# Low halves of the second set of fast FFN weight forms moved from VectorE to ScalarE and accumulating GpSimd DMAs

A Trainium2 kernel in raw Bass, reviewed for correctness before it was run.

## The reference

~~~python
import math
import jax, jax.numpy as jnp
from jax import lax
import numpy as np
D_MODEL = 1024
BATCH = 1
SEQ = 512
DEPTH = 2
N_MEM = 256
D_MIX = D_MODEL
D_DIFF = D_MIX // 2
N_DIFF_HEADS = 4
DIFF_V_DIM = D_DIFF // N_DIFF_HEADS
DIFF_QK_DIM = DIFF_V_DIM // 2
ROPE_DIM = DIFF_QK_DIM // 4
ROPE_THETA = 500000.0
D_GMLP = D_MIX - D_DIFF
N_GMLP_GROUPS = 4
GMLP_GROUP_DIM = D_GMLP // N_GMLP_GROUPS
CHUNK = 128
Q_BLOCK = 128
N_CROSS_HEADS = 4
CROSS_HEAD_DIM = D_MODEL // N_CROSS_HEADS
D_FF = ((8 * D_MODEL // 3 + 255) // 256) * 256
D_IN = 3 * D_DIFF + 2 * D_GMLP
NORM_EPS = 1e-6
NEG_INF = -1e30
kernel_name = 'hybrid_diffattn_gmlp_macaron'
def rms_norm(x, g):
    xf = x.astype(jnp.float32)
    y = xf * lax.rsqrt(jnp.mean(xf * xf, axis=-1, keepdims=True) + NORM_EPS)
    return (y * g.astype(jnp.float32)).astype(x.dtype)
def layer_norm(x, g, b):
    xf = x.astype(jnp.float32)
    mu = jnp.mean(xf, axis=-1, keepdims=True)
    xc = xf - mu
    y = xc * lax.rsqrt(jnp.mean(xc * xc, axis=-1, keepdims=True) + NORM_EPS)
    return (y * g.astype(jnp.float32) + b.astype(jnp.float32)).astype(x.dtype)
def swiglu(x, wgu, wd):
    gate, up = jnp.split(x @ wgu, 2, axis=-1)
    return (jax.nn.silu(gate) * up) @ wd
def rope_tables(positions):
    inv_freq = 1.0 / (ROPE_THETA ** (jnp.arange(0, ROPE_DIM, 2, dtype=jnp.float32) / ROPE_DIM))
    ang = positions.astype(jnp.float32)[..., None] * inv_freq
    return jnp.cos(ang), jnp.sin(ang)
def partial_rope(t, cos, sin):
    c = cos[:, :, None, None, :].astype(t.dtype)
    s = sin[:, :, None, None, :].astype(t.dtype)
    half = ROPE_DIM // 2
    t1 = t[..., :half]
    t2 = t[..., half:ROPE_DIM]
    return jnp.concatenate([t1 * c - t2 * s, t2 * c + t1 * s, t[..., ROPE_DIM:]], axis=-1)
def diff_attention(q, k, v, lam):
    b, s = q.shape[0], q.shape[1]
    nb = s // Q_BLOCK
    k1 = k[..., 0, :].transpose(0, 2, 1, 3)
    k2 = k[..., 1, :].transpose(0, 2, 1, 3)
    vh = v.transpose(0, 2, 1, 3)
    qb = (q * (DIFF_QK_DIM ** -0.5)).reshape(b, nb, Q_BLOCK, N_DIFF_HEADS, 2, DIFF_QK_DIM)
    qb = qb.transpose(1, 0, 3, 4, 2, 5)
    key_pos = jnp.arange(s)
    lam32 = lam.astype(jnp.float32)
    def one_block(args):
        qblk, start = args
        q_pos = start + jnp.arange(Q_BLOCK)
        causal = key_pos[None, :] <= q_pos[:, None]
        s1 = jnp.einsum('bhqd,bhkd->bhqk', qblk[:, :, 0], k1).astype(jnp.float32)
        s2 = jnp.einsum('bhqd,bhkd->bhqk', qblk[:, :, 1], k2).astype(jnp.float32)
        p1 = jax.nn.softmax(jnp.where(causal, s1, NEG_INF), axis=-1)
        p2 = jax.nn.softmax(jnp.where(causal, s2, NEG_INF), axis=-1)
        w = (p1 - lam32 * p2).astype(vh.dtype)
        return jnp.einsum('bhqk,bhkd->bhqd', w, vh)
    out = lax.map(one_block, (qb, jnp.arange(nb) * Q_BLOCK))
    return out.transpose(1, 0, 3, 2, 4).reshape(b, s, N_DIFF_HEADS, DIFF_V_DIM)
def chunked_spatial_gating(u, v, ws, bs, ln_g, ln_b):
    b, s = u.shape[0], u.shape[1]
    vn = layer_norm(v, ln_g, ln_b)
    vc = vn.reshape(b, s // CHUNK, CHUNK, N_GMLP_GROUPS, GMLP_GROUP_DIM)
    causal = jnp.tril(jnp.ones((CHUNK, CHUNK), dtype=bool))
    w = jnp.where(causal[None], ws, 0)
    mixed = jnp.einsum('gts,bnsgc->bntgc', w, vc) + bs.T[None, None, :, :, None]
    return (u * mixed.reshape(b, s, N_GMLP_GROUPS, GMLP_GROUP_DIM)).reshape(b, s, D_GMLP)
def cross_attention(hn, mem_n, wq, wkv, wo):
    b, s = hn.shape[0], hn.shape[1]
    m = mem_n.shape[1]
    q = (hn @ wq).reshape(b, s, N_CROSS_HEADS, CROSS_HEAD_DIM)
    kv = (mem_n @ wkv).reshape(b, m, 2, N_CROSS_HEADS, CROSS_HEAD_DIM)
    sc = jnp.einsum('bshd,bmhd->bhsm', q, kv[:, :, 0]).astype(jnp.float32) * (CROSS_HEAD_DIM ** -0.5)
    p = jax.nn.softmax(sc, axis=-1).astype(hn.dtype)
    o = jnp.einsum('bhsm,bmhd->bshd', p, kv[:, :, 1]).reshape(b, s, D_MODEL)
    return o @ wo
def setup_inputs(seed: int = 0) -> dict:
    key = jax.random.key(seed)
    ks = jax.random.split(key, 32)
    f32 = jnp.float32
    def nrm(k, shape, fan_in):
        return jax.random.normal(k, shape, f32) * (fan_in ** -0.5)
    def gain(k, shape):
        return 1.0 + 0.02 * jax.random.normal(k, shape, f32)
    L = DEPTH
    return {
        'x': jax.random.normal(ks[0], (BATCH, SEQ, D_MODEL), f32),
        'mem': jax.random.normal(ks[1], (BATCH, N_MEM, D_MODEL), f32),
        'positions': jnp.broadcast_to(jnp.arange(SEQ, dtype=jnp.int32)[None, :], (BATCH, SEQ)),
        'ffn1_norm': gain(ks[2], (L, D_MODEL)),
        'ffn1_wgu': nrm(ks[3], (L, D_MODEL, 2 * D_FF), D_MODEL),
        'ffn1_wd': nrm(ks[4], (L, D_FF, D_MODEL), D_FF),
        'mix_norm': gain(ks[5], (L, D_MODEL)),
        'w_in': nrm(ks[6], (L, D_MODEL, D_IN), D_MODEL),
        'lam_q1': 0.1 * jax.random.normal(ks[7], (L, DIFF_QK_DIM), f32),
        'lam_k1': 0.1 * jax.random.normal(ks[8], (L, DIFF_QK_DIM), f32),
        'lam_q2': 0.1 * jax.random.normal(ks[9], (L, DIFF_QK_DIM), f32),
        'lam_k2': 0.1 * jax.random.normal(ks[10], (L, DIFF_QK_DIM), f32),
        'subln': gain(ks[11], (L, DIFF_V_DIM)),
        'gmlp_ln_g': gain(ks[12], (L, N_GMLP_GROUPS, GMLP_GROUP_DIM)),
        'gmlp_ln_b': 0.02 * jax.random.normal(ks[13], (L, N_GMLP_GROUPS, GMLP_GROUP_DIM), f32),
        'gmlp_ws': nrm(ks[14], (L, N_GMLP_GROUPS, CHUNK, CHUNK), CHUNK),
        'gmlp_bs': gain(ks[15], (L, N_GMLP_GROUPS, CHUNK)),
        'w_out': nrm(ks[16], (L, D_MIX, D_MODEL), D_MIX),
        'cross_norm': gain(ks[17], (L, D_MODEL)),
        'mem_norm': gain(ks[18], (L, D_MODEL)),
        'cross_wq': nrm(ks[19], (L, D_MODEL, D_MODEL), D_MODEL),
        'cross_wkv': nrm(ks[20], (L, D_MODEL, 2 * D_MODEL), D_MODEL),
        'cross_wo': nrm(ks[21], (L, D_MODEL, D_MODEL), D_MODEL),
        'ffn2_norm': gain(ks[22], (L, D_MODEL)),
        'ffn2_wgu': nrm(ks[23], (L, D_MODEL, 2 * D_FF), D_MODEL),
        'ffn2_wd': nrm(ks[24], (L, D_FF, D_MODEL), D_FF),
        'final_norm': gain(ks[25], (D_MODEL,)),
    }
def reference(x, mem, positions, ffn1_norm, ffn1_wgu, ffn1_wd, mix_norm, w_in,
              lam_q1, lam_k1, lam_q2, lam_k2, subln, gmlp_ln_g, gmlp_ln_b, gmlp_ws,
              gmlp_bs, w_out, cross_norm, mem_norm, cross_wq, cross_wkv, cross_wo,
              ffn2_norm, ffn2_wgu, ffn2_wd, final_norm):
    b, s = x.shape[0], x.shape[1]
    cos, sin = rope_tables(positions)
    h = x
    for i in range(DEPTH):
        h = h + 0.5 * swiglu(rms_norm(h, ffn1_norm[i]), ffn1_wgu[i], ffn1_wd[i])
        hn = rms_norm(h, mix_norm[i])
        proj = hn @ w_in[i]
        q, k, v, gu, gv = jnp.split(
            proj, [D_DIFF, 2 * D_DIFF, 3 * D_DIFF, 3 * D_DIFF + D_GMLP], axis=-1)
        q = partial_rope(q.reshape(b, s, N_DIFF_HEADS, 2, DIFF_QK_DIM), cos, sin)
        k = partial_rope(k.reshape(b, s, N_DIFF_HEADS, 2, DIFF_QK_DIM), cos, sin)
        v = v.reshape(b, s, N_DIFF_HEADS, DIFF_V_DIM)
        lam_init = 0.8 - 0.6 * math.exp(-0.3 * i)
        lam = (jnp.exp(jnp.sum(lam_q1[i].astype(jnp.float32) * lam_k1[i].astype(jnp.float32)))
               - jnp.exp(jnp.sum(lam_q2[i].astype(jnp.float32) * lam_k2[i].astype(jnp.float32)))
               + lam_init)
        attn = diff_attention(q, k, v, lam)
        attn = (rms_norm(attn, subln[i]) * (1.0 - lam_init)).reshape(b, s, D_DIFF)
        gu = jax.nn.gelu(gu, approximate=False).reshape(b, s, N_GMLP_GROUPS, GMLP_GROUP_DIM)
        gv = jax.nn.gelu(gv, approximate=False).reshape(b, s, N_GMLP_GROUPS, GMLP_GROUP_DIM)
        gm = chunked_spatial_gating(gu, gv, gmlp_ws[i], gmlp_bs[i], gmlp_ln_g[i], gmlp_ln_b[i])
        h = h + jnp.concatenate([attn, gm], axis=-1) @ w_out[i]
        h = h + cross_attention(rms_norm(h, cross_norm[i]), rms_norm(mem, mem_norm[i]),
                                cross_wq[i], cross_wkv[i], cross_wo[i])
        h = h + 0.5 * swiglu(rms_norm(h, ffn2_norm[i]), ffn2_wgu[i], ffn2_wd[i])
    return rms_norm(h, final_norm)
_drawn_inputs = setup_inputs
def setup_inputs(seed=0):
    import zlib
    import numpy as np
    out = dict(_drawn_inputs(seed))
    spreads = {}
    factors = {'ffn1_norm': 4.313,
     'lam_q2': 5.189,
     'subln': 4.606,
     'gmlp_ln_g': 8.0,
     'gmlp_ln_b': 8.0,
     'gmlp_bs': 5.954,
     'cross_norm': 8.0,
     'mem_norm': 8.0,
     'ffn2_norm': 6.488,
     'final_norm': 2.816}
    for name, (base, spread) in spreads.items():
        noise = np.random.default_rng([zlib.crc32(name.encode()), seed]).standard_normal(out[name].shape)
        drawn = base * np.exp(spread * noise) if base else spread * noise
        out[name] = __import__('jax').numpy.asarray(drawn.astype(out[name].dtype))
    for name, factor in factors.items():
        out[name] = (out[name] * factor).astype(out[name].dtype)
    return out
~~~

## The kernel before

This version passed the check below.

Parts that the change does not touch are left out, as marked.

~~~python
import math
from contextlib import ExitStack
import numpy as np
import concourse.bass as bass
from concourse import mybir
P = 128
D = 1024
S = 512
M = 256
LAYERS = 2
FF = 2816
KT = D // P
ST = S // P
MT = M // P
HT = FF // P
HK = HT // 2
HEADS = 4
HALF = 8
EPS = 1e-6
QK_SCALE = 64.0 ** -0.5
CROSS_SCALE = 256.0 ** -0.5
NEG = -1e30
UP1 = 0
GV = UP1 + 20
QQ = GV + 2
KK = QQ + 2
GU = KK + 2
VV = GU + 2
CK = VV + 2
CV = CK + 4
WO = CV + 4
WQ = WO + 4
CO = WQ + 4
UP2 = CO + 4
UNITS = UP2 + 20
assert UNITS % 2 == 0
STAGES = 4
BULK = 168 * 128
G_FFN1, G_FINAL, G_MIX, G_CROSS, G_FFN2, G_MEM, G_SUBLN = 0, 16, 24, 40, 56, 72, 88
HS = S // 2
FAST = 18
WHOLE = HT - FAST
CHUNKS = 8
FFN_UNITS = 20
# ... lines 45 to 57 left out
FFN_ORDER = ffn_order()
FFN_AT = {name: n for n, name in enumerate(name for name in FFN_ORDER if name[0] != "S")}
# ... lines 60 to 74 left out
def macaron_kernel(nc, x, mem, positions, ffn1_norm, ffn1_wgu, ffn1_wd, mix_norm, w_in,
# ... lines 76 to 81 left out
    ALU = mybir.AluOpType
    ACT = mybir.ActivationFunctionType
    AX = mybir.AxisListType
    ds = bass.ds
    ctx = ExitStack()
    with ctx:
        def sem(name):
            return ctx.enter_context(nc.semaphore(name))
# ... lines 90 to 151 left out
        form_lo = sb("form_lo", [P, 2048], f32r, w_lo_at + 192)
        sraw = [sb("sraw0", [P, 2048], f32, w_hi_at + 8 * K1 + 256), sb("sraw1", [P, 2048], f32, w_lo_at + 8 * K1 + 256)]
        sums = sb("sums", [P, 4, S], f32, sumsq_at)
        G = sb("G", [P, 2, S], f32, aux_at)
        U = sb("U", [P, 2, S], f32, aux_at + 4 * K1)
# ... lines 157 to 166 left out
        Gn = sb("Gn", [P, S], f32, sh + 83 * K1)
        more_hi = sb("more_hi", [P, 2, 1536], f32r, sh + 64 * K1 + 64)
        more_lo = sb("more_lo", [P, 2, 1536], f32r, sh + 76 * K1 + 192)
        assert sh + 88 * K1 + 192 <= 229344, sh + 88 * K1
        gu = sb("gu", [P, HEADS, S], f32, sh)
# ... lines 172 to 215 left out
        FIN_BANK = (0, 2, 4, 6)
        STAT_BANK, STAT_COL = FIN_BANK[2] + 1, 3 * P
        ps = ctx.enter_context(nc.psum_tensor("ps", [P, 8, 512], f32))
# ... lines 219 to 261 left out
        s_loaded = [sem("s_loaded0"), sem("s_loaded1")]
        s_split = sem("s_split")
        first_rounded = sem("first_rounded")
        first_forms = sem("first_forms")
        second_rounded = sem("second_rounded")
        second_forms = sem("second_forms")
        first_product = sem("first_product")
        second_product = sem("second_product")
# ... lines 270 to 274 left out
        u0_read = sem("u0_read")
        x_read = sem("x_read")
        fast_silu = sem("fast_silu")
        fast_scaled = sem("fast_scaled")
        fast_prod = sem("fast_prod")
        n_gated = sem("n_gated")
        n_silu = sem("n_silu")
        n_scaled = sem("n_scaled")
        n_read = sem("n_read")
        n_done = sem("n_done")
        wn_rounded = sem("wn_rounded")
        wn_ready = sem("wn_ready")
        d_done = sem("d_done")
        d_read = sem("d_read")
        hid_rounded = sem("hid_rounded")
        hid_ready = sem("hid_ready")
        small_loaded = sem("small_loaded")
        ws_masked = sem("ws_masked")
        gelu_ready = sem("gelu_ready")
        var_ready = sem("var_ready")
        rstd_ready = sem("rstd_ready")
        vn_final = sem("vn_final")
        vn_rounded = sem("vn_rounded")
        vn_ready = sem("vn_ready")
        qk_copied = sem("qk_copied")
# ... lines 300 to 353 left out
        CHAIN = ST * 4 + 2 * ST + ST + 16 * 3 + HEADS * 2 + 1 + 2 * HEADS
# ... lines 355 to 405 left out
        def _(sp):
            def load(L, u, i, per, parts):
                assert len(parts) == 2
                sp.wait_ge(w_split, unit_no(L, u, i, per) + 1)
                for (a, k, c, src) in parts:
                    dst = raw[:, u % 2, a:a + k * c].rearrange("p (k c) -> p k c", c=c)
                    sp.dma_start(dst, src.rearrange("o (k p) c -> (o p) k c", p=P))\
                      .then_inc(w_loaded[u % 2], 16)
            def first_load():
                for n in range(4):
                    for g in range(2):
                        c = g * 1024 + n * 256
                        dst = raw[:, 0, c:c + 256].rearrange("p (k c) -> p k c", c=P)
                        src = ffn1_wgu[0, n * 256:(n + 1) * 256, g * FF:g * FF + P]
                        sp.dma_start(dst, src.rearrange("(k p) c -> p k c", p=P)).then_inc(first_loaded[n], 16)
            def load_down(L, u, tiles, half, wd):
                sp.wait_ge(w_split, unit_no(L, u) + 1)
                n = len(tiles)
                dst = raw[:, u % 2, 0:n * 512].rearrange("p (t c) -> p t c", c=512)
                for a, b in ((0, n - 1), (n - 1, n)):
                    src = wd[L, (tiles[0] + a) * P:(tiles[0] + b) * P, half * 512:(half + 1) * 512]
                    sp.dma_start(dst[:, a:b, :], src.rearrange("(t p) c -> p t c", p=P)).then_inc(w_loaded[u % 2], 16)
            def ffn_loads(L, up, wgu, wd):
                F = 2 * L + (up == UP2)
                for kind, i in FFN_ORDER:
                    if kind == "S":
                        if i < 2:
                            sp.wait_ge(w_used, used(L, up + 1))
                        else:
                            sp.wait_ge(s_split, fast_no(F, i - 2))
                        col = fast_tile(i) * P
                        for a, c in ((1024, col), (0, col + FF)):
                            sp.dma_start(sraw[i % 2][:, a:a + 1024].rearrange("p (k c) -> p k c", c=P),
                                         wgu[L, :, c:c + P].rearrange("(k p) c -> p k c", p=P)).then_inc(s_loaded[i % 2], 16)
                        continue
                    u = up + FFN_AT[kind, i]
                    if (L, u) == (0, 0):
                        first_load()
                    elif kind == "N":
                        col = i * P
                        load(L, u, 0, 2, [(0, KT, P, wgu[slice(L, L + 1), :, ds(col, P)]),
                                          (1024, KT, P, wgu[slice(L, L + 1), :, ds(col + FF, P)])])
                    else:
# ... lines 449 to 459 left out
            for t in range(ST):
                sp.dma_start(x_in[:, t, :], x[0, t * P:(t + 1) * P, :]).then_inc(x_loaded[t], 16)
            for L in range(0, LAYERS):
                ffn_loads(L, UP1, ffn1_wgu, ffn1_wd)
# ... lines 464 to 473 left out
            for n in range(2):
                for c in range(2):
                    for t in (2 * n, 2 * n + 1):
                        sp.wait_ge(fin_ready if t % 2 == 0 else fin_ready_v, 2 * n + c + 1)
                        sp.dma_start(out[0, t * P:(t + 1) * P, c * 512:(c + 1) * 512], o_sb[:, t, c * 512:(c + 1) * 512])\
                          .then_inc(out_stored, 16)
            sp.wait_ge(out_stored, 16 * ST * 2)
        @block.gpsimd
        def _(pool):
            pool.memset(ident[:, :], 0.0).then_inc(setup_pool, 1)
            pool.memset(ones[:, :], 1.0).then_inc(setup_pool, 1)
            pool.memset(rb[:, 0:3 * P], 0.0).then_inc(setup_pool, 1)
            pool.memset(m_half[:, :], -0.5).then_inc(setup_pool, 1)
            pool.wait_ge(setup_pool, 4)
            pool.affine_select(out=ident[:, :], in_=ident[:, :], compare_op=ALU.not_equal, fill=1.0,
                               base=0, pattern=[[-1, P]], channel_multiplier=1).then_inc(setup_pool, 1)
            for n, shift in enumerate((0, -64, 64)):
                last = pool.affine_select(out=rb[:, n * P:(n + 1) * P], in_=rb[:, n * P:(n + 1) * P],
                                          compare_op=ALU.is_ge, fill=NEG, base=shift, pattern=[[-1, P]],
                                          channel_multiplier=1)
            last.then_inc(setup_pool, 1)
            def clear_sum(first_sum):
                pool.memset(sumsq[:, :], 0.0).then_inc(sum_ready, 1)
            def add_square(sq_no, before, m2):
                pool.wait_ge(sq_ready, sq_no)
                pool.wait_ge(sum_ready, before)
                pool.tensor_tensor(out=sumsq[:, :], in0=sumsq[:, :], in1=tmp[:, m2, :], op=ALU.add)\
                    .then_inc(sum_ready, 1)
            def inverse_rms(n):
                pool.wait_ge(ms_ready, n)
                pool.tensor_tensor(out=rtok[:, :], in0=msq[:, :], in1=m_half[:, 0:ST], op=ALU.pow)\
                    .then_inc(r_ready, 1)
            def stage_sums(L, stage, stats_before):
                if L * 4 + stats_before > 1:
                    pool.wait_ge(stat_done, L * 4 + stats_before - 1)
                if stage in (0, 3):
                    pool.wait_ge(second_forms, fast_no(2 * L + stage // 3, FAST - 1))
                clear_sum(0)
                for m in range(KT):
                    if (L, stage, m) != (LAYERS - 1, 3, KT - 1):
                        add_square(tile_no(L, stage, m) - KT, sum_no(L, stage, m) - 1, m % 2)
            for L in range(0, LAYERS):
                inverse_rms(L * 4 + 1)
                stage_sums(L, 0, 1)
                inverse_rms(L * 4 + 2)
                pool.wait_ge(small_loaded, L * 64 + 64)
                pool.affine_select(out=wsr[:, :, :], in_=wsr[:, :, :], compare_op=ALU.is_ge, fill=0.0,
                                   base=0, pattern=[[0, HEADS], [-1, P]], channel_multiplier=1)\
                    .then_inc(ws_masked, 1)
                pool.wait_ge(var_ready, L + 1)
                pool.tensor_tensor(out=rstd[:, :, :], in0=vareps[:, :, :],
                                   in1=m_half[:, :].rearrange("p (a b) -> p a b", b=HEADS), op=ALU.pow)\
                    .then_inc(rstd_ready, 1)
                pool.wait_ge(mem_ms_ready, L + 1)
                pool.tensor_tensor(out=mss[:, 2, :], in0=mss[:, 1, :], in1=m_half[:, 0:MT], op=ALU.pow)\
                    .then_inc(mem_r_ready, 1)
                for hd in range(HEADS):
                    pool.wait_ge(oms_ready, L * 4 + hd + 1)
                    pool.tensor_tensor(out=rh[:, :], in0=msh[:, :], in1=m_half[:, 0:ST], op=ALU.pow)\
                        .then_inc(rh_powered, 1)
                    pool.wait_ge(rh_powered, L * 4 + hd + 1)
                    pool.tensor_tensor(out=rh[:, :], in0=rh[:, :], in1=rs[:, hd, 0, :], op=ALU.mult)\
                        .then_inc(rh_ready, 1)
                stage_sums(L, 1, 2)
                inverse_rms(L * 4 + 3)
                stage_sums(L, 2, 3)
                inverse_rms(L * 4 + 4)
                stage_sums(L, 3, 4)
            inverse_rms(LAYERS * 4 + 1)
        @block.scalar
        def _(act):
            def load_gains(dst, src):
                act.dma_start(dst, src).then_inc(gains_loaded, 16)
            act.dma_start(rows[G_FFN1:G_FFN1 + LAYERS * KT, :], ffn1_norm.rearrange("l (t p) -> (l t) p", p=P))\
               .then_inc(ffn1_gain_loaded, 16)
            for col, g in ((G_MIX, mix_norm), (G_CROSS, cross_norm), (G_FFN2, ffn2_norm),
                           (G_MEM, mem_norm)):
                load_gains(rows[col:col + LAYERS * KT, :], g.rearrange("l (t p) -> (l t) p", p=P))
            load_gains(rows[G_FINAL:G_FINAL + KT, :], final_norm.rearrange("(t p) -> t p", p=P))
            load_gains(rows[G_SUBLN:G_SUBLN + LAYERS, :], subln)
# ... lines 554 to 563 left out
            def round_tile(no, m, gcol):
                act.wait_ge(h_ready, no)
                act.activation(hn_hi[:, slice(m, m + 1), :], h[:, slice(m, m + 1), :], ACT.Copy,
                               scale=gains[:, slice(gcol, gcol + 1)]).then_inc(hn_rounded, 1)
            def square_tile(m, b, sum_before):
                if sum_before > 0:
# ... lines 570 to 630 left out
            def ffn(L, f, up, stage, rb_no, gain, next_gain, next_unit):
                F = 2 * L + f
# ... lines 633 to 638 left out
                def pair_scaled(k):
                    if k >= 2:
                        act.wait_ge(t_made, F * 12 + 3 * (k - 1))
                    for b in range(2):
                        last = act.activation(tb[:, k % 2, b, :], h[:, k + 4 * b, :], ACT.Copy,
                                              scale=gains[:, gain + k + 4 * b:gain + k + 4 * b + 1])
                    last.then_inc(t_scaled, 1)
                def pair_rounded(k):
# ... lines 647 to 666 left out
                def first_plain(q):
# ... lines 668 to 670 left out
                    else:
                        act.wait_ge(w_used, base + 5)
                    act.activation(form_hi[:, 0:1024], sraw[q % 2][:, 1024:2048], ACT.Copy).then_inc(first_rounded, 1)
                def first_sums(q):
                    if q:
                        act.wait_ge(first_product, step_no(F, q - 1, 3))
                    act.wait_ge(form_summed, 3 * (fast_no(F, q) - 1) + 2)
                    act.activation(form_hi[:, 1024:2048], sums[:, 2:4, :].rearrange("p a c -> p (a c)"), ACT.Copy)\
                       .then_inc(first_rounded, 1)
                def second_plain(q):
                    if q < 2:
                        act.wait_ge(n_done, F + 1)
                    else:
                        act.wait_ge(second_product, step_no(F, q - 2, 3))
                    act.activation(more_hi[:, q % 2, 1024:1536], sraw[q % 2][:, 512:1024], ACT.Copy).then_inc(second_rounded, 1)
                def second_sums(q):
                    act.wait_ge(form_summed, 3 * fast_no(F, q))
                    act.activation(more_hi[:, q % 2, 0:1024], sums[:, 0:2, :].rearrange("p a c -> p (a c)"), ACT.Copy)\
                       .then_inc(second_rounded, 1)
                def copy_y(q):
                    act.wait_ge(first_product, step_no(F, q, 1))
                    if q >= 2:
                        act.wait_ge(hid_ready, hid_no(F, fast_tile(q - 2)))
                    else:
                        act.wait_ge(t_ready, F * 4 + 4)
                    act.activation(G[:, q % 2, 0:HS], ps[:, pair(q) + 1, HS:S], ACT.Copy).then_inc(y_copied, 1)
                def copy_b(q):
                    act.wait_ge(first_product, step_no(F, q, 2))
                    if q >= 2:
                        act.wait_ge(fast_prod, fast_no(F, q - 2))
                    act.activation(U[:, q % 2, 0:HS], ps[:, pair(q), 0:HS], ACT.Copy).then_inc(b_copied, 1)
# ... lines 702 to 757 left out
                first_sums(0)
                second_plain(0)
                whole_silu(3)
                second_sums(0)
                whole_hid(3)
                down_round(1, 0)
                down_round(1, 1)
                for n in range(FAST):
# ... lines 766 to 773 left out
                    if n == 0:
                        second_plain(1)
                        second_sums(1)
                    else:
                        copy_c(n - 1)
# ... lines 779 to 793 left out
                    if n and n + 1 < FAST:
                        second_plain(n + 1)
                        second_sums(n + 1)
                final = (L, f) == (LAYERS - 1, 1)
                fast_hid(FAST - 2)
# ... lines 799 to 801 left out
                act.wait_ge(second_product, step_no(F, FAST - 2, 3))
                act.activation(more_hi[:, 0, :], raw[:, u % 2, 0:1536], ACT.Copy).then_inc(w_rounded, FFN_UNITS - 3)
                fast_silu_(FAST - 1)
                down_round(CHUNKS - 1, 1)
                fast_hid(FAST - 1)
                def round_next(n):
                    u = next_unit + n
                    act.wait_ge(w_loaded[n], 32 * (L * (UNITS // 2) + u // 2 + 1))
                    if n:
                        act.wait_ge(s_split, fast_no(F, FAST - 1))
                    else:
                        act.wait_ge(first_product, step_no(F, FAST - 1, 3))
                    act.activation(w_hi[:, n, :], raw[:, n, :], ACT.Copy).then_inc(w_rounded, 1)
                act.wait_ge(second_forms, fast_no(F, FAST - 1))
                for m in range(KT):
                    if m == 2 and not final:
# ... lines 818 to 828 left out
            for L in range(0, LAYERS):
# ... lines 830 to 845 left out
                for t in range(ST):
                    act.activation(k_tok[:, t, :], ps[:, t, :], ACT.Gelu, scale=rtok[:, t:t + 1])\
                       .then_inc(gelu_ready, 1)
                for t in range(MT):
# ... lines 850 to 902 left out
                def round_mg(half):
                    act.wait_ge(mem_turned, L * 2 + half + 1)
                    for n in range(4):
                        m = 4 * half + n
                        act.activation(mg_hi[:, m, :], ps[:, 4 + n // 2, (n % 2) * M:(n % 2 + 1) * M], ACT.Copy,
                                       scale=gains[:, slice(L * KT + G_MEM + m, L * KT + G_MEM + m + 1)]).then_inc(mg_rounded, 1)
                round_gm(0)
                round_gm(1)
# ... lines 911 to 934 left out
                def exponentials(s):
                    qb, b = s % 4, s % 2
                    N = (qb + 1) * P
# ... lines 938 to 1026 left out
            for t in (0, 2):
                for c in range(2):
                    act.activation(o_sb[:, t, c * 512:(c + 1) * 512], ps[:, FIN_BANK[t] + c, :],
                                   ACT.Copy, scale=rtok[:, t:t + 1]).then_inc(fin_ready, 1)
        @block.vector
        def _(dve):
# ... lines 1033 to 1048 left out
            def add_tile(products, m, bank, factor):
                dve.wait_ge(w_used, products)
                dve.scalar_tensor_tensor(out=h[:, slice(m, m + 1), :], in0=ps[:, bank:bank + 1, :], scalar=factor,
                                         in1=h[:, slice(m, m + 1), :], op0=ALU.mult, op1=ALU.add).then_inc(h_ready, 1)
            def low_tile(no, m, gcol):
                dve.wait_ge(hn_rounded, no)
# ... lines 1055 to 1101 left out
            dve.wait_ge(x_squared, ST)
            dve.tensor_scalar(msq[:, :], xsq[:, :], 1.0 / D, EPS, ALU.mult, ALU.add).then_inc(ms_ready, 1)
            dve.wait_ge(setup_pe, 3)
            setup(dve.tensor_copy(pos_t[:, :], ps[:, 7, LAYERS * KT:LAYERS * KT + ST]))
            dve.wait_ge(lam_loaded, 16 * 4)
            for n in range(2):
                setup(dve.tensor_tensor(out=lam_pr[:, n, :, :],
                                        in0=lam_in[:, 2 * n, :].rearrange("p (l d) -> p l d", d=64),
                                        in1=lam_in[:, 2 * n + 1, :].rearrange("p (l d) -> p l d", d=64), op=ALU.mult))
            dve.tensor_reduce(lam_s[:, :, :], lam_pr[:, :, :, :], AX.X, ALU.add).then_inc(lam_sums_ready, 1)
            split_unit(0, 1)
            def angles():
# ... lines 1114 to 1116 left out
                setup(dve.tensor_scalar(ang[:, 1, :, :], ang[:, 0, :, :], 1.0 / (2 * math.pi), None, ALU.mult))
                setup(dve.tensor_scalar(ang[:, 1, :, :], ang[:, 1, :, :], magic, None, ALU.add))
                setup(dve.tensor_scalar(ang[:, 1, :, :], ang[:, 1, :, :], -magic, None, ALU.add))
                c1 = 6.28125
                c2 = float(round((2 * math.pi - c1) * 2 ** 20) / 2 ** 20)
                c3 = 2 * math.pi - c1 - c2
                for c in (c1, c2, c3):
                    setup(dve.scalar_tensor_tensor(out=ang[:, 0, :, :], in0=ang[:, 1, :, :], scalar=-c,
                                                   in1=ang[:, 0, :, :], op0=ALU.mult, op1=ALU.add))
                setup(dve.tensor_scalar(ang[:, 1, :, :], ang[:, 0, :, :], 3.1415925, -3.1415925, ALU.min, ALU.max))
                setup(dve.tensor_scalar(ang[:, 2, :, :], ang[:, 1, :, :], -1.0, None, ALU.mult))
                setup(dve.tensor_tensor(out=ang[:, 2, :, :], in0=ang[:, 2, :, :], in1=ang[:, 1, :, :], op=ALU.max))
                dve.tensor_scalar(ang[:, 2, :, :], ang[:, 2, :, :], -1.0, math.pi / 2, ALU.mult, ALU.add)\
                   .then_inc(angles_ready, 1)
            angles()
            def head_gains():
# ... lines 1133 to 1137 left out
                for l in range(LAYERS):
                    setup(dve.tensor_scalar(neg_lam[:, l:l + 1], neg_lam[:, l:l + 1], -(0.8 - 0.6 * math.exp(-0.3 * l)),
                                            None, ALU.add))
            def ffn(L, f, up, stage, stat_no, next_gain, next_unit):
                F = 2 * L + f
                base = unit_no(L, up)
                final = (L, f) == (LAYERS - 1, 1)
                def pair_made(k):
# ... lines 1146 to 1153 left out
                    dve.wait_ge(t_made, no + 2)
                    dve.tensor_tensor(out=t[3], in0=t[1], in1=b[2], op=ALU.add).then_inc(t_made, 1)
                def pair_low(k):
                    dve.wait_ge(t_rounded, F * 4 + k + 1)
# ... lines 1158 to 1190 left out
                def gate0(q):
                    dve.wait_ge(y_copied, fast_no(F, q))
                    dve.tensor_tensor(out=G[:, q % 2, 0:HS], in0=ps[:, pair(q), 0:HS], in1=G[:, q % 2, 0:HS], op=ALU.add)\
                       .then_inc(g0_read, 1)
                def gate0_scale(q):
# ... lines 1196 to 1221 left out
                def form_sums(q):
                    dve.wait_ge(s_loaded[q % 2], 32 * (F * (FAST // 2) + q // 2 + 1))
                    if F or q:
                        dve.wait_ge(second_forms, fast_no(F, q) - 1)
                    no = 3 * (fast_no(F, q) - 1)
                    a21, a22, a11, a12 = (sraw[q % 2][:, n * 512:(n + 1) * 512] for n in range(4))
                    dve.tensor_tensor(out=sums[:, 1:3, :], in0=sraw[q % 2][:, 512:1536].rearrange("p (a c) -> p a c", c=512),
                                      in1=a21.unsqueeze(1).to_broadcast([P, 2, 512]), op=ALU.add)\
                       .then_inc(form_summed, 1)
                    dve.wait_ge(form_summed, no + 1)
                    dve.tensor_tensor(out=sums[:, 3, :], in0=sums[:, 1, :], in1=a11, op=ALU.add).then_inc(form_summed, 1)
                    dve.wait_ge(form_summed, no + 2)
                    dve.tensor_tensor(out=sums[:, 0, :], in0=sums[:, 3, :], in1=a12, op=ALU.add).then_inc(form_summed, 1)
                def first_plain(q):
                    dve.wait_ge(first_rounded, 2 * (fast_no(F, q) - 1) + 1)
                    dve.tensor_tensor(out=form_lo[:, 0:1024], in0=sraw[q % 2][:, 1024:2048],
                                      in1=form_hi[:, 0:1024].bitcast(f32), op=ALU.subtract).then_inc(first_forms, 1)
                def first_sums(q):
                    dve.wait_ge(first_rounded, 2 * fast_no(F, q))
                    dve.tensor_tensor(out=form_lo[:, 1024:2048], in0=sums[:, 2:4, :].rearrange("p a c -> p (a c)"),
                                      in1=form_hi[:, 1024:2048].bitcast(f32), op=ALU.subtract).then_inc(first_forms, 1)
                def second_plain(q):
                    dve.wait_ge(second_rounded, 2 * (fast_no(F, q) - 1) + 1)
                    dve.tensor_tensor(out=more_lo[:, q % 2, 1024:1536], in0=sraw[q % 2][:, 512:1024],
                                      in1=more_hi[:, q % 2, 1024:1536].bitcast(f32), op=ALU.subtract).then_inc(s_split, 1)
                def second_sums(q):
                    dve.wait_ge(second_rounded, 2 * fast_no(F, q))
                    dve.tensor_tensor(out=more_lo[:, q % 2, 0:1024], in0=sums[:, 0:2, :].rearrange("p a c -> p (a c)"),
                                      in1=more_hi[:, q % 2, 0:1024].bitcast(f32), op=ALU.subtract).then_inc(second_forms, 1)
                def third_split(half):
                    u = up + FFN_AT["N", 3]
                    dve.wait_ge(wn_rounded, wn_rounded_no(F, 1 + half))
                    dve.tensor_tensor(out=n3_half(n3_lo, half), in0=n3_half(raw[:, u % 2, :], half),
                                      in1=n3_half(n3_hi, half).bitcast(f32), op=ALU.subtract)\
                       .then_inc((wn_ready, w_split)[half], 1)
                def down_split(c, p):
                    u = up + FFN_AT["DA" if p < 2 else "DB", c]
                    dve.wait_ge(wn_rounded, wn_rounded_no(F, 3 + 4 * c + p))
                    dve.tensor_tensor(out=piece(wn_lo, hid_lo, c, p), in0=raw_quarter(u, p, len(chunk_tiles(c))),
                                      in1=piece(wn_hi, hid_hi, c, p).bitcast(f32), op=ALU.subtract)\
                       .then_inc((wn_ready, w_split)[p % 2], 2 if (c, p) == (CHUNKS - 1, 1) else 1)
                def add_part(c, m):
# ... lines 1264 to 1266 left out
                    dve.scalar_tensor_tensor(out=h[:, m, :], in0=ps[:, down_bank(c, m), :], scalar=0.5, in1=h[:, m, :],
                                             op0=ALU.mult, op1=ALU.add).then_inc(d_read, 1)
                def add_gap(n, gap):
                    c, ends = gap_ends(n, gap)
                    for m in ends:
                        add_part(c, m)
                def add_last(m):
                    dve.wait_ge(d_done, d_no(F, CHUNKS - 1, m))
                    dve.wait_ge(d_read, d_read_no(F, CHUNKS - 2, m))
                    dve.scalar_tensor_tensor(out=h[:, m, :], in0=ps[:, down_bank(CHUNKS - 1, m), :], scalar=0.5,
                                             in1=h[:, m, :], op0=ALU.mult, op1=ALU.add).then_inc(h_ready, 1)
                at_first = (L, f) == (0, 0)
                def first_pairs():
# ... lines 1280 to 1287 left out
                if at_first:
# ... lines 1289 to 1308 left out
                    whole_gate(2)
                    down_split(0, 3)
                    whole_scale(2)
                    whole_product(2)
                    form_sums(0)
                    whole_low(2)
                    first_plain(0)
                    add_part(0, 0)
                    first_sums(0)
                    add_part(0, 1)
                    whole_gate(3)
                    add_part(0, 2)
                    second_plain(0)
                    add_part(0, 3)
                    whole_scale(3)
                    whole_product(3)
                    add_part(0, 4)
                    second_sums(0)
                    add_part(0, 5)
                    whole_low(3)
                    add_part(0, 6)
                    down_split(1, 0)
                    add_part(0, 7)
                    down_split(1, 1)
                else:
                    slot_low(3, "N", 2, 0, 2048)
                    dve.wait_ge(rb_ready, L * 3 + (1 if f == 0 else 3))
                    whole_gate(0)
                    third_split(0)
                    whole_scale(0)
# ... lines 1339 to 1349 left out
                    pair_low(2)
                    pair_low(3)
                    down_split(0, 2)
                    whole_gate(2)
                    down_split(0, 3)
                    whole_scale(2)
                    whole_product(2)
                    form_sums(0)
                    whole_low(2)
                    first_plain(0)
                    first_sums(0)
                    whole_gate(3)
                    second_plain(0)
                    whole_scale(3)
                    add_part(0, 0)
                    whole_product(3)
                    add_part(0, 1)
                    second_sums(0)
                    add_part(0, 2)
                    whole_low(3)
                    add_part(0, 3)
                    down_split(1, 0)
                    add_part(0, 4)
                    down_split(1, 1)
                    add_part(0, 5)
                    add_part(0, 6)
                    add_part(0, 7)
                for n in range(FAST):
                    c, r = gap_products(n)[0], (n - 4) % 3 if n >= 4 else None
                    if n == 0 and not at_first:
                        form_sums(1)
                    if n >= 2:
                        fast_product_(n - 2)
                        second_plain(n)
                    if n == 4:
                        down_split(c, 0)
                    if n >= 2:
                        hid_low(fast_tile(n - 2), G[:, n % 2, :])
                    if n:
                        add_gap(n - 1, 2)
                    if n >= 4:
                        second_sums(n)
                    gate0(n)
                    gate0_scale(n)
                    if n in (2, 3):
                        second_sums(n)
                    if n == 0 and at_first:
                        form_sums(1)
                    if n + 1 < FAST:
                        first_plain(n + 1)
                    if n == 0:
                        second_plain(1)
                        second_sums(1)
                        first_sums(1)
                        add_gap(0, 1)
                        down_split(1, 2)
                    elif n < 4:
                        form_sums(n + 1)
                        up1(n - 1)
                        add_gap(n, 0)
                        if n == 1:
                            down_split(1, 3)
                        gate1(n - 1)
                        first_sums(n + 1)
                        up0(n - 1)
# ... lines 1415 to 1442 left out
                u = up + FFN_UNITS - 1
                dve.tensor_tensor(out=more_lo[:, 0, :], in0=raw[:, u % 2, 0:1536], in1=more_hi[:, 0, :].bitcast(f32),
                                  op=ALU.subtract)
                gate1(FAST - 1)
# ... lines 1447 to 1482 left out
            for L in range(0, LAYERS):
# ... lines 1484 to 1493 left out
                for t in range(ST):
# ... lines 1495 to 1502 left out
                    link(last)
                dve.tensor_scalar(vareps[:, :, :], mv[:, :, :, 1], EPS, None, ALU.add).then_inc(var_ready, 1)
                dve.wait_ge(mem_sq_ready, L * 2 + 2)
                dve.tensor_scalar(mss[:, 1, :], mss[:, 0, :], 1.0 / D, EPS, ALU.mult, ALU.add).then_inc(mem_ms_ready, 1)
                split_unit(L, KK)
                dve.wait_ge(rstd_ready, L + 1)
                for t in range(ST):
# ... lines 1510 to 1513 left out
                    link(dve.tensor_tensor(out=k_tok[:, t, :], in0=k_tok[:, t, :], in1=ln_g[:, :], op=ALU.mult))
                    dve.tensor_tensor(out=k_tok[:, t, :], in0=k_tok[:, t, :], in1=ln_b[:, :], op=ALU.add)\
                       .then_inc(vn_final, 1)
                for t in range(ST):
# ... lines 1518 to 1527 left out
                def rotate(n, tok):
# ... lines 1529 to 1536 left out
                    dve.tensor_tensor(out=part[:, :, 0:HALF], in0=a[:, :, 0:HALF], in1=b[:, :, HALF:], op=ALU.subtract)
                    dve.tensor_tensor(out=part[:, :, HALF:], in0=a[:, :, HALF:], in1=b[:, :, 0:HALF], op=ALU.add)\
                       .then_inc(qk_roped, 1)
                    dve.wait_ge(qk_roped, L * 8 + n + 1)
# ... lines 1541 to 1617 left out
                def maxima(s):
                    qb, b = s % 4, s % 2
                    N = (qb + 1) * P
# ... lines 1621 to 1631 left out
                def attn_weights(s):
                    hd, qb, b = s // 4, s % 4, s % 2
                    N = (qb + 1) * P
# ... lines 1635 to 1755 left out
        def _(pe):
# ... lines 1757 to 1801 left out
            def ffn(L, f, up, stage):
                F = 2 * L + f
# ... lines 1804 to 1954 left out
                def fast_step(q, *parts):
                    b = q % 2
                    X, W, Y = ps[:, pair(q), 0:HS], ps[:, pair(q) + 1, 0:HS], ps[:, pair(q) + 1, HS:S]
# ... lines 1958 to 1962 left out
                    if 1 in parts:
                        pe.wait_ge(first_forms, 2 * fast_no(F, q) - 1)
                        if q >= 3:
                            pe.wait_ge(x_read, fast_no(F, q - 3))
# ... lines 1967 to 1973 left out
                    if 2 in parts:
                        pe.wait_ge(first_forms, 2 * fast_no(F, q))
                        pe.wait_ge(g0_read, fast_no(F, q))
                        if q == 0:
# ... lines 1978 to 1981 left out
                    if 4 in parts:
                        pe.wait_ge(second_forms, fast_no(F, q))
                        pe.wait_ge(b_copied, fast_no(F, q))
                        fast_part(X, 512, more, mixed(0), False).then_inc(second_product, 1)
# ... lines 1986 to 1988 left out
                    if 6 in parts:
                        pe.wait_ge(s_split, fast_no(F, q))
                        pe.wait_ge(u1_read, fast_no(F, q))
                        fast_part(W, 1024, more, mixed(3), False).then_inc(second_product, 1)
# ... lines 1993 to 2051 left out
            for L in range(0, LAYERS):
# ... lines 2053 to 2175 left out
                for s in range(19):
                    late = s % 4 == 1 and s > 1
                    if s < 16:
                        hd, qb, b = s // 4, s % 4, s % 2
                        N = (qb + 1) * P
# ... lines 2181 to 2329 left out
_INS = ['x', 'mem', 'positions', 'ffn1_norm', 'ffn1_wgu', 'ffn1_wd', 'mix_norm', 'w_in', 'lam_q1', 'lam_k1',
        'lam_q2', 'lam_k2', 'subln', 'gmlp_ln_g', 'gmlp_ln_b', 'gmlp_ws', 'gmlp_bs', 'w_out', 'cross_norm',
        'mem_norm', 'cross_wq', 'cross_wkv', 'cross_wo', 'ffn2_norm', 'ffn2_wgu', 'ffn2_wd', 'final_norm']
def kernel(**inputs):
# ... lines 2334 to 2339 left out
    for name in _INS:
        a = _np.ascontiguousarray(inputs[name])
        arrays[f"in_{name}_dram"] = a
        args.append(nc.dram_tensor(f"in_{name}_dram", a.shape, _mybir.dt.from_np(a.dtype), kind="ExternalInput").ap())
    args.append(nc.dram_tensor("out_dram", (1, S, D), _mybir.dt.float32, kind="ExternalOutput").ap())
# ... lines 2345 to 2348 left out
~~~

## The change

The change takes load off VectorE in the fast FFN loop, where it subtracted the rounded `more_hi` from the raw weights to make `more_lo`. ScalarE now also writes the negated rounded value into `more_lo`. A GpSimd DMA with `accum_op=ALU.add` then adds the raw value, leaving raw minus rounded. GpSimd raises `s_split` and `second_forms` once each DMA has landed, and the sync engine also waits on `first_forms` before it refills `sraw`.

~~~diff
--- before.py
+++ after.py
@@ -283,8 +283,9 @@
         n_read = sem("n_read")
         n_done = sem("n_done")
         wn_rounded = sem("wn_rounded")
         wn_ready = sem("wn_ready")
+        low_added = sem("low_added")
         d_done = sem("d_done")
         d_read = sem("d_read")
         hid_rounded = sem("hid_rounded")
         hid_ready = sem("hid_ready")
@@ -432,8 +433,9 @@
                         if i < 2:
                             sp.wait_ge(w_used, used(L, up + 1))
                         else:
                             sp.wait_ge(s_split, fast_no(F, i - 2))
+                            sp.wait_ge(first_forms, 2 * fast_no(F, i - 2))
                         col = fast_tile(i) * P
                         for a, c in ((1024, col), (0, col + FF)):
                             sp.dma_start(sraw[i % 2][:, a:a + 1024].rearrange("p (k c) -> p k c", c=P),
                                          wgu[L, :, c:c + P].rearrange("(k p) c -> p k c", p=P)).then_inc(s_loaded[i % 2], 16)
@@ -511,10 +513,23 @@
                 clear_sum(0)
                 for m in range(KT):
                     if (L, stage, m) != (LAYERS - 1, 3, KT - 1):
                         add_square(tile_no(L, stage, m) - KT, sum_no(L, stage, m) - 1, m % 2)
+            def second_lows(F):
+                for q in range(FAST):
+                    b = q % 2
+                    pool.wait_ge(second_rounded, 2 * (fast_no(F, q) - 1) + 1)
+                    pool.dma_start(more_lo[:, b, 1024:1536], sraw[b][:, 512:1024], accum_op=ALU.add).then_inc(low_added, 16)
+                    pool.wait_ge(low_added, 16 * (2 * fast_no(F, q) - 1))
+                    pool.sem_inc(s_split, 1)
+                    pool.wait_ge(second_rounded, 2 * fast_no(F, q))
+                    pool.dma_start(more_lo[:, b, 0:1024], sums[:, 0:2, :].rearrange("p a c -> p (a c)"), accum_op=ALU.add)\
+                        .then_inc(low_added, 16)
+                    pool.wait_ge(low_added, 16 * 2 * fast_no(F, q))
+                    pool.sem_inc(second_forms, 1)
             for L in range(0, LAYERS):
                 inverse_rms(L * 4 + 1)
+                second_lows(2 * L)
                 stage_sums(L, 0, 1)
                 inverse_rms(L * 4 + 2)
                 pool.wait_ge(small_loaded, L * 64 + 64)
                 pool.affine_select(out=wsr[:, :, :], in_=wsr[:, :, :], compare_op=ALU.is_ge, fill=0.0,
@@ -537,8 +552,9 @@
                 stage_sums(L, 1, 2)
                 inverse_rms(L * 4 + 3)
                 stage_sums(L, 2, 3)
                 inverse_rms(L * 4 + 4)
+                second_lows(2 * L + 1)
                 stage_sums(L, 3, 4)
             inverse_rms(LAYERS * 4 + 1)
         @block.scalar
         def _(act):
@@ -681,13 +697,16 @@
                     if q < 2:
                         act.wait_ge(n_done, F + 1)
                     else:
                         act.wait_ge(second_product, step_no(F, q - 2, 3))
-                    act.activation(more_hi[:, q % 2, 1024:1536], sraw[q % 2][:, 512:1024], ACT.Copy).then_inc(second_rounded, 1)
+                    act.activation(more_hi[:, q % 2, 1024:1536], sraw[q % 2][:, 512:1024], ACT.Copy)
+                    act.activation(more_lo[:, q % 2, 1024:1536], sraw[q % 2][:, 512:1024], ACT.Copy, scale=-1.0)\
+                       .then_inc(second_rounded, 1)
                 def second_sums(q):
                     act.wait_ge(form_summed, 3 * fast_no(F, q))
-                    act.activation(more_hi[:, q % 2, 0:1024], sums[:, 0:2, :].rearrange("p a c -> p (a c)"), ACT.Copy)\
-                       .then_inc(second_rounded, 1)
+                    act.activation(more_hi[:, q % 2, 0:1024], sums[:, 0:2, :].rearrange("p a c -> p (a c)"), ACT.Copy)
+                    act.activation(more_lo[:, q % 2, 0:1024], sums[:, 0:2, :].rearrange("p a c -> p (a c)"), ACT.Copy,
+                                   scale=-1.0).then_inc(second_rounded, 1)
                 def copy_y(q):
                     act.wait_ge(first_product, step_no(F, q, 1))
                     if q >= 2:
                         act.wait_ge(hid_ready, hid_no(F, fast_tile(q - 2)))
@@ -1239,16 +1258,8 @@
                 def first_sums(q):
                     dve.wait_ge(first_rounded, 2 * fast_no(F, q))
                     dve.tensor_tensor(out=form_lo[:, 1024:2048], in0=sums[:, 2:4, :].rearrange("p a c -> p (a c)"),
                                       in1=form_hi[:, 1024:2048].bitcast(f32), op=ALU.subtract).then_inc(first_forms, 1)
-                def second_plain(q):
-                    dve.wait_ge(second_rounded, 2 * (fast_no(F, q) - 1) + 1)
-                    dve.tensor_tensor(out=more_lo[:, q % 2, 1024:1536], in0=sraw[q % 2][:, 512:1024],
-                                      in1=more_hi[:, q % 2, 1024:1536].bitcast(f32), op=ALU.subtract).then_inc(s_split, 1)
-                def second_sums(q):
-                    dve.wait_ge(second_rounded, 2 * fast_no(F, q))
-                    dve.tensor_tensor(out=more_lo[:, q % 2, 0:1024], in0=sums[:, 0:2, :].rearrange("p a c -> p (a c)"),
-                                      in1=more_hi[:, q % 2, 0:1024].bitcast(f32), op=ALU.subtract).then_inc(second_forms, 1)
                 def third_split(half):
                     u = up + FFN_AT["N", 3]
                     dve.wait_ge(wn_rounded, wn_rounded_no(F, 1 + half))
                     dve.tensor_tensor(out=n3_half(n3_lo, half), in0=n3_half(raw[:, u % 2, :], half),
@@ -1317,14 +1328,12 @@
                     first_sums(0)
                     add_part(0, 1)
                     whole_gate(3)
                     add_part(0, 2)
-                    second_plain(0)
                     add_part(0, 3)
                     whole_scale(3)
                     whole_product(3)
                     add_part(0, 4)
-                    second_sums(0)
                     add_part(0, 5)
                     whole_low(3)
                     add_part(0, 6)
                     down_split(1, 0)
@@ -1358,14 +1367,12 @@
                     whole_low(2)
                     first_plain(0)
                     first_sums(0)
                     whole_gate(3)
-                    second_plain(0)
                     whole_scale(3)
                     add_part(0, 0)
                     whole_product(3)
                     add_part(0, 1)
-                    second_sums(0)
                     add_part(0, 2)
                     whole_low(3)
                     add_part(0, 3)
                     down_split(1, 0)
@@ -1379,28 +1386,21 @@
                     if n == 0 and not at_first:
                         form_sums(1)
                     if n >= 2:
                         fast_product_(n - 2)
-                        second_plain(n)
                     if n == 4:
                         down_split(c, 0)
                     if n >= 2:
                         hid_low(fast_tile(n - 2), G[:, n % 2, :])
                     if n:
                         add_gap(n - 1, 2)
-                    if n >= 4:
-                        second_sums(n)
                     gate0(n)
                     gate0_scale(n)
-                    if n in (2, 3):
-                        second_sums(n)
                     if n == 0 and at_first:
                         form_sums(1)
                     if n + 1 < FAST:
                         first_plain(n + 1)
                     if n == 0:
-                        second_plain(1)
-                        second_sums(1)
                         first_sums(1)
                         add_gap(0, 1)
                         down_split(1, 2)
                     elif n < 4:
~~~

## The check

The check is the build for the chip, then a run in the instruction-level simulator with its race detector on. The run must end, and the outputs must be finite and agree with the reference within bounds. The ways it can end:

A. it passes
B. a data race: two accesses to the same memory (SBUF, PSUM or DRAM) that nothing orders, a PSUM bank conflict among them
C. a semaphore race: a wait that different increments can meet, or an increment or clear that is not ordered with a wait and can change what the wait sees
D. deadlock or hang: instructions wait on each other for ever, whether the build finds the cycle, the simulator stops, or the run times out
E. NaN or inf turns up in an output or on the way
F. wrong values: finite, but they differ from the reference by more than the check allows
G. a read of memory that was never written or still holds another tile's data, or an access out of bounds
H. the build refuses the kernel: no space, an operand or instruction that the hardware rules do not allow, or a check of the builder such as low-precision accumulation
I. the chip stops the program with an error

## The review, before the run

**`more_lo` writers and reader.** ScalarE writes -round(raw), the DMA adds raw, and PE reads.
- The pool waits `second_rounded` at 2·(no-1)+1 for the plain part and 2·no for the sums. ScalarE increments once per part, on the second of its two activations, so in-order completion also covers `more_hi`.
- PE waits `second_forms` and `s_split`, which are raised only after `low_added` is full.
- Reuse of a slot is guarded by `act.wait_ge(second_product, step_no(F, q - 2, 3))`. `second_sums(q)` follows in ScalarE order. Safe.

**`low_added`.** Each DMA adds 16, and the waits are 16·(2no-1) and then 16·2no. Only one DMA is in flight at a time, so no partial count can satisfy a wait. All DVE increments of `s_split` and `second_forms` shown are removed, leaving GpSimd as the only visible producer.

**First use, q < 2.** `Gn` (sh+83K to 85K) lies inside slot 1 of `more_lo` (sh+82K+192 to 88K+192), at elements 208 to 720. ScalarE is a new writer there.
- Its `second_sums(1)` waits `form_summed` at 3·fast_no(F,1). DVE issues `form_sums(1)` after `whole_low(3)`, the last visible user of `Gn`, in both branches.
- `second_plain(1)` writes only from 86K+192.
- `second_plain(0)` follows `n_done` and a `form_summed` wait. Slot 0's other aliases are in lines not shown.

**`sraw` refill.** `s_split` no longer implies DVE progress. The new `sp.wait_ge(first_forms, 2 * fast_no(F, i - 2))` restores that, because `form_sums` and `first_plain` precede `first_sums` on DVE. ScalarE's reads are covered through `second_rounded` and `first_rounded`. At the end, `round_next(1)` waits `s_split`, after `round_next(0)` has waited `first_product`.

**`sums`.** `form_sums(q+1)` waits `second_forms` for q, which covers the ScalarE and DMA reads of rows 0 and 1. DVE's own `first_sums(q)` read of rows 2 and 3 used to be covered by a later DVE increment. DVE no longer raises `second_forms`, so that read needs another cover. This is a same-engine write after read. A strict detector might object, unless another DVE wait covers the read. `clear_sum` touches only row 0, after the pool's own waits.

**Progress.** `second_lows(2L)` sits after `inverse_rms(L*4+1)` and `second_lows(2L+1)` after `inverse_rms(L*4+4)`. The following `stage_sums` already waited for the last `second_forms`, so no earlier pool work is delayed. The pool's order of plain then sums per q matches ScalarE's order. The extra SP wait for S3 needs `first_sums(1)`, which precedes `down_split(1, 2)` and depends on `first_product` of q=0, not on that load. No cycle found.

**Numerics.** Rounding is symmetric in sign, so -hi + raw is the same difference as before. An implementation that cast raw to f32r before adding would lose the low part.

**Build legality.** This deserves the least trust. These are the kernel's first GpSimd DMAs, and they combine accumulation with an f32 source and an f32r destination.
- The Trainium skill's page "DMA: Bandwidth & Descriptors" allows accumulate and cast only on the GpSimd queue, and treats any float32r destination as a cast. The queue is therefore right, but the page does not state that the two may be combined.
- The skill's SBUF page describes a 16 KiB descriptor carveout. The assert allows addresses up to 229344 of 229376, so a carveout at the top, or one turned off, would be a problem. The visible persistent buffers plus `sh` leave room for one at the bottom.
- Shapes agree ([P,512] and [P,1024]), and rows are contiguous.

Chances: A 0.43, B 0.16, C 0.01, D 0.03, E 0.01, F 0.07, G 0.01, H 0.27, I 0.01.

Forecast: A

## The result

The version passed the check. It also gave the right result on a Trainium2 chip.

## An earlier try

An earlier version of this change failed with a data race:

~~~text
RaceCondition: Single-core race (core 0)
WRITE(sraw1_94) without proper synchronization with prior op READ(sraw1_94) which is DVE instruction #115, but this WRITE is only synchronized with DVE instructions through #109. The current op is SDMA packets on HWDGE queue of SP (qSPDynamicHW) engines 0,1,2,3,4,5,6,7,8,9,10,11,12,13,14,15 (#34 on engine 0).
Prior Instruction I-5321 : DVE TensorTensor wait:S[first_rounded]>=3 out=[dt.float32r@form_lo_92_set:[[2048, 128], [1, 1024]]] in=[dt.float32@sraw1_94_set+1024:[[2048, 128], [1, 1024]], dt.float32@form_hi_91_set:[[2048, 128], [1, 1024]]] op=AluOpType.subtract  update:S[first_forms]++1
Current Instruction I-207 :  SP DMACopy wait:S[s_split]>=2 out=[dt.float32@sraw1_94_set+1024:[[2048, 128], [128, 8], [1, 128]]] in=[dt.float32@in_ffn1_wgu_dram_set+896:[[5632, 128], [720896, 8], [1, 128]]] queue=qSPDynamicHW mode=Copy oob_is_err=True cce_op=AluOpType.bypass single_packet=False ant_dge_precooked=True  update:S[s_loaded1]+=16
~~~

From that version to this one:

~~~diff
--- before.py
+++ after.py
@@ -428,18 +428,19 @@
                     sp.dma_start(dst[:, a:b, :], src.rearrange("(t p) c -> p t c", p=P)).then_inc(w_loaded[u % 2], 16)
             def ffn_loads(L, up, wgu, wd):
                 F = 2 * L + (up == UP2)
                 for kind, i in FFN_ORDER:
                     if kind == "S":
                         if i < 2:
                             sp.wait_ge(w_used, used(L, up + 1))
                         else:
                             sp.wait_ge(s_split, fast_no(F, i - 2))
+                            sp.wait_ge(first_forms, 2 * fast_no(F, i - 2))
                         col = fast_tile(i) * P
                         for a, c in ((1024, col), (0, col + FF)):
                             sp.dma_start(sraw[i % 2][:, a:a + 1024].rearrange("p (k c) -> p k c", c=P),
                                          wgu[L, :, c:c + P].rearrange("(k p) c -> p k c", p=P)).then_inc(s_loaded[i % 2], 16)
                         continue
                     u = up + FFN_AT[kind, i]
                     if (L, u) == (0, 0):
                         first_load()
                     elif kind == "N":
~~~

## Which parts matter

Each of these was run through the same check:

- the change without its part at lines 515 to 541 (from `for L in range(0, LAYERS):`) of the kernel before: deadlocked ("DeadlockException: Deadlock detected! / simulate(): machine quiescent with 14 timeline(s) still parked — deadlock: /   core 0 I-10016: parked on SemWait { wait: SyncWait { sync_type: semaphore, id: 154, ant_name: Some("first_forms"), wait_mode: sem_ge_imm, wait_value: Some(3), wait_reg: None }, receive_overhead_ns: 12 }")
- the change without its part at lines 685 to 1250 (from `act.activation(more_hi[:, q % 2, 1024:1536], sraw[q % 2][:, 512:1024],`) of the kernel before: read memory that it had not written, or went out of bounds ("RuntimeError: Attempt to read data for sbuf tensor more_lo_110 (id: 67) accessed memory that's uninitialized")

## Why

**Refill of `sraw`.** The earlier try decides this place.
- Before the change DVE raised `s_split`, so that wait also told the sync engine how far DVE had read. Now the pool raises it after its own DMA lands, and for the refill that raced it says nothing of DVE's `first_plain`.
- The race text shows exactly this. The DMA into `sraw1` waited only `S[s_split]>=2`, and nothing ordered it after the DVE subtract that waits `first_rounded>=3` and reads `sraw1` from column 1024.
- By `2 * (fast_no(F, q) - 1) + 1`, a value of 3 means `fast_no` is 2. That is F=0, q=1 if the count starts at 1, as `form_sums` suggests. The refill is then load S3.
- This version adds `sp.wait_ge(first_forms, 2 * fast_no(F, i - 2))`, which is 4 there. DVE runs `form_sums(1)`, `first_plain(1)` and `first_sums(1)` in that order, so a value of 4 covers all three.
- `s_split` still covers the pool's DMA read and ScalarE's `second_plain` read.

**Starting value of `more_lo`.** An accumulating DMA reads its destination before it writes. ScalarE's activation with `scale=-1.0` puts -round(raw) there first, and `second_rounded` is raised only on that second activation. The run without the part at lines 685 to 1250 (ScalarE's new writes; the DVE helper definitions in that range come back, but their shown calls stay removed) read uninitialised `more_lo`, so this write is a needed seed. Raising `second_rounded` on the first activation instead would let the DMA meet a write still in flight (not run).

**Who raises the semaphores.** With the pool part left out, the run deadlocked.
- In DVE's order, trip n = 0 issues `form_sums(1)` before `first_plain(1)`. `form_sums(1)` waits for `second_forms` at 1, and no shown instruction raises it any more.
- The printed waiter needs `first_forms` at 3. The shown line that gives 3 is PE's `pe.wait_ge(first_forms, 2 * fast_no(F, q) - 1)` for q = 1.
- So PE waits for `first_plain(1)`, which stands behind the parked `form_sums(1)`. The message does not name the engine, so this is a reading of the code.
- `second_lows(2 * L)` precedes `stage_sums(L, 0, 1)`, which itself waits for the last `second_forms`. Swapping the two would make the pool wait for its own later increment (not run).

**Completion of the DMA.** Each DMA adds 16 to `low_added`, and the pool waits for 16·(2·no-1) and then 16·2·no before the next step. With one DMA in flight, no other DMA can fill the count. Only then does `pool.sem_inc` release PE. Releasing PE at issue would let it read -round(raw) alone or a half-updated tile (not run).

**Reuse of `more_lo` and `sums`.** For q of 2 and above, ScalarE's `second_plain(q)` waits `second_product` of q-2, and `second_sums(q)` follows it in ScalarE's order. `form_sums(q + 1)` waits `second_forms` of q, after the DMA has read rows 0 and 1 of `sums`. DVE's own earlier read of rows 2 and 3 comes before it, and the detector reported no race on this pair; that does not show that DVE's program order alone covers it.

**Numerics.** ScalarE rounds -raw, which equals -round(raw) if rounding is symmetric in sign; then -hi + raw is the old difference, apart from how the DMA rounds it. The passing comparison and the correct chip result agree with this but do not show that the two are equal bit for bit.

**Not settled.** Nothing shown says how the DMA rounds its sum into an f32r tile. For load S3 a wait for 3 would already cover DVE's `form_sums(1)` and `first_plain(1)`, the shown DVE reads of that slot. In trips n = 1 to 3, however, `form_sums(n + 1)` follows `first_plain(n + 1)`, so the odd count alone would not cover it there (not run). Several waits and buffer aliases lie in lines left out.

## On a chip

This version gave the right result on a Trainium2 chip, but that does not prove every timing safe. The Trainium skill's "DMA: Bandwidth & Descriptors" page says that an accumulate reads its destination and writes it later with nothing holding the bytes in between, so the semaphores in the code carry the safety. Nothing shown tells how the chip rounds an accumulated sum into an f32r tile.

## The review in hindsight

The forecast of A was right. The step that decided it was the refill of `sraw`: "`s_split` no longer implies DVE progress. The new `sp.wait_ge(first_forms, 2 * fast_no(F, i - 2))` restores that". The earlier try failed with a race at that very place for want of that line. The review also named the program order of `form_sums`, `first_plain` and `first_sums`, which is why the line covers those DVE reads of `sraw`.

Its check that the pool is the only producer of `second_forms` fits the deadlock seen without the pool part. Its account of ScalarE writing -round(raw) before the DMA adds fits the uninitialised read seen without the ScalarE part, though the review did not say that the accumulate reads its destination.

Two flaws: its list of `more_lo` writers left out DVE's late `dve.tensor_tensor(out=more_lo[:, 0, :], in0=raw[:, u % 2, 0:1536]`, which the change keeps. It also called `whole_low(3)` "the last visible user of `Gn`", but no printed line apart from the definition names `Gn`, so that was a supposition and should have been marked as one. The place it trusted least, an accumulating GpSimd DMA into f32r, built and gave right values. It was fair to flag, since no text shown states that the combination is allowed.

## What to carry to other kernels

When a semaphore's increment moves to another engine, list every waiter and ask which reads and writes by the old engine the wait also covered; for each, find another ordering that still covers it or add a wait, as `sraw` needed here. Check too that the new producer's increments stand, in its own program order, before any wait of its own that needs them. Treat the destination of an accumulating DMA as an input: it must be written, and that write complete, before the DMA starts.
